# A change to a kernel

A Trainium2 kernel in Tile for eight cores. Each change is traced through the code before it is run; then its result is given, and at the end why.

## The inputs

From the reference program:

~~~python
D_MODEL = 1024
BATCH = 1
SEQ = 1024
DEPTH = 1
N_HEADS = 16
HEAD_DIM = 64
ATTN_WIDTH = N_HEADS * HEAD_DIM
KV_LATENT = 128
IDX_HEADS = 8
IDX_DIM = 64
TOPK_MAX = 256
Q_BLOCK = 128
RNN_WIDTH = 1024
RNN_BLOCKS = 16
RNN_BLOCK_DIM = RNN_WIDTH // RNN_BLOCKS
CONV_WIDTH = 4
LRU_C = 8.0
NORM_EPS = 1e-6
SPLITS = (ATTN_WIDTH, KV_LATENT, IDX_HEADS * IDX_DIM, IDX_DIM, IDX_HEADS, ATTN_WIDTH, RNN_WIDTH, RNN_WIDTH, 2 * D_MODEL)
IN_WIDTH = sum(SPLITS)
kernel_name = 'hybrid_dsa_rglru_gated_block'
_drawn_inputs = setup_float32
def setup_float32(seed: int = 0) -> dict:
    key = jax.random.key(0)
    ks = jax.random.split(key, 24)
    f32 = jnp.float32
    def nrm(k, shape, scale):
        return jax.random.normal(k, shape, f32) * scale
    u = jax.random.uniform(ks[20], (DEPTH, RNN_WIDTH), f32, minval=0.9, maxval=0.999)
    return {
        'x': jax.random.normal(ks[0], (BATCH, SEQ, D_MODEL), f32),
        'norm_gain': 1.0 + nrm(ks[1], (DEPTH, D_MODEL), 0.01),
        'w_in': nrm(ks[2], (DEPTH, D_MODEL, IN_WIDTH), D_MODEL ** -0.5),
        'b_merge': nrm(ks[3], (DEPTH, 2 * D_MODEL), 0.01),
        'kv_norm_gain': 1.0 + nrm(ks[4], (DEPTH, KV_LATENT), 0.01),
        'w_uk': nrm(ks[5], (DEPTH, N_HEADS, KV_LATENT, HEAD_DIM), KV_LATENT ** -0.5),
        'w_uv': nrm(ks[6], (DEPTH, N_HEADS, KV_LATENT, HEAD_DIM), KV_LATENT ** -0.5),
        'idx_ln_gain': 1.0 + nrm(ks[7], (DEPTH, IDX_DIM), 0.01),
        'idx_ln_bias': nrm(ks[8], (DEPTH, IDX_DIM), 0.01),
        'w_attn_proj': nrm(ks[9], (DEPTH, ATTN_WIDTH, D_MODEL), ATTN_WIDTH ** -0.5),
        'conv_w': nrm(ks[10], (DEPTH, CONV_WIDTH, RNN_WIDTH), CONV_WIDTH ** -0.5),
        'conv_b': nrm(ks[11], (DEPTH, RNN_WIDTH), 0.01),
        'w_rg_a': nrm(ks[12], (DEPTH, RNN_BLOCKS, RNN_BLOCK_DIM, RNN_BLOCK_DIM), RNN_BLOCK_DIM ** -0.5),
        'b_rg_a': nrm(ks[13], (DEPTH, RNN_WIDTH), 0.01),
        'w_rg_x': nrm(ks[14], (DEPTH, RNN_BLOCKS, RNN_BLOCK_DIM, RNN_BLOCK_DIM), RNN_BLOCK_DIM ** -0.5),
        'b_rg_x': nrm(ks[15], (DEPTH, RNN_WIDTH), 0.01),
        'lru_lambda': jnp.log(u) - jnp.log1p(-u),
        'w_rnn_proj': nrm(ks[16], (DEPTH, RNN_WIDTH, D_MODEL), RNN_WIDTH ** -0.5),
        'w_out': nrm(ks[17], (DEPTH, D_MODEL, D_MODEL), D_MODEL ** -0.5),
        'final_norm_gain': 1.0 + nrm(ks[18], (D_MODEL,), 0.01),
    }
def setup_float32(seed=0):
    import zlib
    import numpy as np
    out = dict(_drawn_inputs(seed))
    spreads = {}
    factors = {'norm_gain': 3.038,
     'b_merge': 25.393,
     'kv_norm_gain': 8.0,
     'idx_ln_gain': 4.535,
     'idx_ln_bias': 6.169,
     'conv_b': 8.0,
     'b_rg_a': 64.0,
     'b_rg_x': 64.0,
     'final_norm_gain': 33.701}
    for name, (base, spread) in spreads.items():
        noise = np.random.default_rng([zlib.crc32(name.encode()), seed]).standard_normal(out[name].shape)
        drawn = base * np.exp(spread * noise) if base else spread * noise
        out[name] = __import__('jax').numpy.asarray(drawn.astype(out[name].dtype))
    for name, factor in factors.items():
        out[name] = (out[name] * factor).astype(out[name].dtype)
    return out
def setup_inputs():
    return {k: jnp.asarray(v).astype(jnp.bfloat16) for k, v in setup_float32(0).items()}
~~~

## The kernel

This version passes the check below. Parts that the changes do not touch are left out, as marked.

~~~python
from statistics import NormalDist
import numpy as np
import concourse.bass as bass
import concourse.tile as tile
from concourse import mybir
from concourse.libnrt import (
    TRN2_NUM_CORES_PER_NODE,
    PhysicalAddress,
    get_dma_mask_from_physical,
    logical_to_physical_core_id,
)
from concourse.kernels.custom_comms.mesh import (
# ... lines 13 to 18 left out
BF = mybir.dt.bfloat16
F32 = mybir.dt.float32
HF = mybir.dt.float16
# ... lines 22 to 60 left out
def kernel(tc, ins, outs):
# ... lines 62 to 69 left out
    with ExitStack() as es:
        const = es.enter_context(tc.sbuf_pool(name="const", bufs=1))
        wp = es.enter_context(tc.sbuf_pool(name="wp", bufs=1))
        big = es.enter_context(tc.sbuf_pool(name="big", bufs=1))
        wk = es.enter_context(tc.sbuf_pool(name="wk", bufs=2))
        sm = es.enter_context(tc.sbuf_pool(name="sm", bufs=2))
        ps = es.enter_context(tc.psum_pool(name="ps", bufs=2))
        def psA(name):
            return ps.tile([128, 1024], F32, tag="A", bufs=2, name=name)
        def psB(name):
            return ps.tile([128, 512], F32, tag="B", bufs=4, name=name)
        def psT(name, dt=HF):
            return ps.tile([128, 8, 128], dt, tag="B", bufs=4, name=name)
# ... lines 83 to 85 left out
        nc.scalar.preload_act_table_set("natural_log_exp_and_others")
        rga = const.tile([128, 2, 128], BF, name="rga")
        nc.gpsimd.memset(rga[:], 0.0)
        wA = wp.tile([128, 8, NA], BF, tag="wA", name="wA")
        for c0, c1 in ((0, 128), (640, 712)):
            nc.sync.dma_start(out=wA[:, :, c0:c1], in_=w_in[:, :, OFF_A + c0:OFF_A + c1])
        xT = big.tile([128, 8, 1024], BF, tag="X16", name="xT")
        xo = const.tile([128, 1024], BF, name="xo")
        xa = []
        for i in range(4):
            t = big.tile([128, 2, 1024], BF, tag=f"p{i}", name=f"xp{i}")
            nc.sync.dma_start(out=t[:], in_=x[256 * i:256 * i + 256, :].rearrange("(a p) n -> p a n", p=128))
            xa += [t[:, 0, :], t[:, 1, :]]
            if i == 0:
                for b in range(2):
                    nc.sync.dma_start(out=xo[64 * b:64 * b + 64, :], in_=x[bass.ds(pid * 64 + 512 * b, 64), :])
        nc.sync.dma_start(out=wA[:, :, 128:640], in_=w_in[:, :, OFF_A + 128:OFF_A + 640])
        prow = const.tile([16, 128], BF, name="prow")
        prow2 = const.tile([16, 128], BF, name="prow2")
        nc.scalar.dma_start(out=prow[0:8, :], in_=ins["norm_gain"][0].rearrange("(k p) -> k p", p=128))
        gB = const.tile([128, 1024], BF, tag="gB", name="gB")
        nc.scalar.dma_start(out=gB[:], in_=ins["norm_gain"][0].partition_broadcast(128))
        def brow(name, ap, n):
            t = const.tile([128, n], BF, name=name)
            nc.scalar.dma_start(out=t[:], in_=ap.partition_broadcast(128))
            return t
        lngB = brow("lngB", ins["idx_ln_gain"][0], 64)
        lnbB = brow("lnbB", ins["idx_ln_bias"][0], 64)
        kvB = brow("kvB", ins["kv_norm_gain"][0], 128)
        tv = const.tile([128, 4], F32, name="tv")
        nc.gpsimd.dma_start(out=tv[:], in_=tvdram[bass.ds(pid * 128, 128), :])
        tvec = tv[:, 0:1]
        nc.gpsimd.dma_start(out=prow2[0:4, :], in_=ins["conv_w"][0])
        for n, key in enumerate(("conv_b", "b_rg_a", "b_rg_x", "lru_lambda")):
            nc.gpsimd.dma_start(out=prow2[4 + n:5 + n, :], in_=ins[key][0:1, :])
        wR = wp.tile([128, 2, 8, 128], BF, name="wR")
        nc.sync.dma_start(out=wR[:, 0], in_=w_in[:, :, bass.ds(pid * 128 + OFF_XR, 128)])
        nc.sync.dma_start(out=wR[:, 1], in_=w_in[:, :, bass.ds(pid * 128 + OFF_GR, 128)])
        for n, key in enumerate(("w_rg_a", "w_rg_x")):
            for b in range(2):
                nc.sync.dma_start(out=rga[64 * b:64 * b + 64, n, 64 * b:64 * b + 64], in_=ins[key][0, b])
        aug = const.tile([128, H + 1024], HF, name="aug")
        nc.sync.dma_start(out=aug[:], in_=cdram[:, :])
        bm4 = const.tile([128, 512], BF, name="bm4")
        for n in range(4):
            nc.sync.dma_start(out=bm4[32 * n:32 * n + 1, :], in_=ins["b_merge"][0:1, 512 * n:512 * n + 512])
        identb = const.tile([128, 128], BF, name="identb")
        with tc.high_priority():
            nc.vector.tensor_scalar(out=identb[:], in0=identf[:], scalar1=0.0, scalar2=None, op0=ALU.is_equal)
        id4 = const.tile([128, 128], BF, name="id4")
        nc.gpsimd.tensor_scalar(out=id4[:], in0=identb[:], scalar1=4.0, scalar2=None, op0=ALU.mult)
        ident = const.tile([128, 128], HF, name="ident")
        with tc.high_priority():
            nc.vector.tensor_scalar(out=ident[:], in0=identf[:], scalar1=0.0, scalar2=None, op0=ALU.is_equal)
        nc.vector.tensor_scalar(out=identf[:], in0=identf[:], scalar1=0.0, scalar2=None, op0=ALU.is_equal)
        eps = const.tile([128, 2], F32, name="eps")
        nc.vector.memset(eps[:, 0:1], 1e-6)
        nc.vector.memset(eps[:, 1:2], 1e-30)
        junk = big.tile([128, 1024], HF, name="junk")
        def rsq(out, in_, n, scale=1.0):
            t = sm.tile([128, 16], F32, tag="powt", name="powt")
            nc.scalar.activation(out=t[:, :n], in_=in_, func=AF.Ln, scale=scale, bias=eps[:, 0:1])
            nc.scalar.activation(out=out, in_=t[:, :n], func=AF.Exp, scale=-0.5)
        def rms_rows(src, name):
            ss = sm.tile([128, 1], F32, tag="ss", name=name + "ss")
            nc.scalar.activation(out=junk[:], in_=src, func=AF.Square, accum_out=ss[:])
            rs = sm.tile([128, 1], F32, tag="rs", name=name + "rs")
            rsq(rs[:], ss[:], 1, 1.0 / 1024)
            return rs
        cols = const.tile([128, 16], F32, name="cols")
        ppt = ps.tile([128, 8], BF, tag="A", name="ppt")
# ... lines 157 to 160 left out
        W = {}
        def wload(name, src):
            t = wp.tile([128, 8, 1024], BF, tag="W", bufs=4, name=name)
            nc.sync.dma_start(out=t[:], in_=src)
            W[name] = t
        wuk = wp.tile([128, 16, 64], BF, name="wuk")
# ... lines 167 to 169 left out
        wuv = wp.tile([128, 16, 64], BF, name="wuv")
# ... lines 171 to 173 left out
        fgB = const.tile([128, 1024], BF, tag="gB", name="fgB")
# ... lines 175 to 186 left out
        wRs = wp.tile([128, 2, 8, 128], HF, tag="wRs", name="wRs")
        wkv = wp.tile([128, 8, 256], HF, tag="wkv", name="wkv")
        wk32 = big.tile([128, 8, 64], F32, tag="f3", name="wk32")
        gkB = gk[:].unsqueeze(2)
        wkm = sm.tile([128, 8], F32, tag="wkm", name="wkm")
        def WK():
            nc.vector.tensor_tensor(out=wk32[:], in0=wA[:, :, 640:704], in1=gkB.to_broadcast([128, 8, 64]), op=ALU.mult)
            nc.vector.tensor_reduce(out=wkm[:], in_=wk32[:], axis=AX.X, op=ALU.add)
            nc.vector.tensor_scalar(out=wkm[:], in0=wkm[:], scalar1=-1.0 / 64, scalar2=None, op0=ALU.mult)
            nc.vector.tensor_tensor(out=wk32[:], in0=wk32[:], in1=wkm[:].unsqueeze(2).to_broadcast([128, 8, 64]), op=ALU.add)
# ... lines 197 to 200 left out
        def CBIAS():
# ... lines 202 to 207 left out
            nc.gpsimd.tensor_tensor(out=cbias[:], in0=cbias[:], in1=sio[:], op=ALU.add)
# ... lines 209 to 220 left out
        def COLS():
            ppt2 = ps.tile([128, 8], BF, tag="A", bufs=2, name="ppt2")
            nc.tensor.transpose(ppt2[:], prow2[0:8, :], identb[0:8, 0:8])
            nc.vector.tensor_copy(cols[:, 8:16], ppt2[:])
        def WRS():
            for n in range(2):
                nc.gpsimd.tensor_tensor(out=wRs[:, n], in0=wR[:, n],
# ... lines 228 to 233 left out
        def RMS():
            X["rs"] = rms_rows(xo[:], "o")
        def XN1():
            X["o"] = big.tile([128, 1024], F32, tag="f4", name="xn_o")
            nc.vector.scalar_tensor_tensor(out=X["o"][:], in0=xo[:], scalar=X["rs"][:, 0:1], in1=gB[:],
# ... lines 239 to 244 left out
        def OWT():
            for t, src, copy in ((xoT, X["h"], nc.scalar.copy), (xoTl, X["l"], nc.vector.tensor_copy)):
                pt = ps.tile([128, 8, 128], HF, tag="A", bufs=2, name="pto")
# ... lines 248 to 250 left out
        def TX(i, copy):
            pt = ps.tile([128, 8, 128], BF, tag="A", bufs=2, name=f"ptx{i}")
# ... lines 253 to 257 left out
        kn = big.tile([128, 8, 2, 2, 64], HF, tag="b2", name="kn")
        junk2 = wk.tile([128, 1024], BF, tag="rl", bufs=3, name="junk2")
# ... lines 260 to 271 left out
        def KM(j):
            pz = ps.tile([128, 2, 192], F32, tag="B", bufs=4, name=f"pz{j}")
# ... lines 274 to 280 left out
        def SQ(j):
            sq = wk.tile([128, 2, 192], F32, tag="rl", bufs=3, name=f"sq{j}")
            nc.scalar.activation(out=sq[:], in_=pzs[j][:], func=AF.Square)
            nc.vector.tensor_reduce(out=ssz[:, 2 * j:2 * j + 2, :], in_=sq[:].rearrange("p a (b c) -> p a b c", c=64),
                                    axis=AX.X, op=ALU.add)
        def KC(b):
            sl = slice(4 * b, 4 * b + 4)
            ez = sm.tile([128, 4], F32, tag="ez", name=f"ez{b}")
            nc.vector.tensor_scalar(out=ez[:], in0=ssx[:, sl], scalar1=WSC * WSC * 1e-6 / 1024,
                                    scalar2=WSC * WSC * 1e-12, op0=ALU.mult, op1=ALU.add)
            mz = sm.tile([128, 4, 2], F32, tag="mz", name=f"mz{b}")
            nc.vector.scalar_tensor_tensor(out=mz[:, :, 1], in0=ssz[:, sl, 2], scalar=1.0 / 64, in1=ez[:],
                                           op0=ALU.mult, op1=ALU.add)
            nc.vector.tensor_tensor(out=mz[:, :, 0], in0=ssz[:, sl, 0], in1=ssz[:, sl, 1], op=ALU.add)
            nc.vector.scalar_tensor_tensor(out=mz[:, :, 0], in0=mz[:, :, 0], scalar=1.0 / 128, in1=ez[:],
                                           op0=ALU.mult, op1=ALU.add)
            nc.scalar.activation(out=mz[:], in_=mz[:], func=AF.Ln)
            nc.scalar.activation(out=rck[:, sl, :], in_=mz[:], func=AF.Exp, scale=-0.5)
        def KC2(b):
            sl = slice(4 * b, 4 * b + 4)
# ... lines 301 to 305 left out
            nc.vector.tensor_tensor(out=k32[:], in0=k32[:], in1=lnbB[:].unsqueeze(1).to_broadcast([128, 4, 64]),
                                    op=ALU.add)
            kb = k32[:].unsqueeze(2).to_broadcast([128, 4, 2, 64])
            nc.scalar.copy(kn[:, sl, 0], kb)
            nc.vector.tensor_tensor(out=kn[:, sl, 1], in0=kb, in1=kn[:, sl, 0], op=ALU.subtract)
        def LAT(b):
            sl = slice(4 * b, 4 * b + 4)
            for j in range(4):
                i = 4 * b + j
                nc.scalar.activation(out=ctmp[:, i, :], in_=pzs[i // 2][:, i % 2, 0:128], func=AF.Copy,
                                     scale=rck[:, i, 0:1])
            nc.gpsimd.tensor_tensor(out=c_nat[:, sl, :], in0=ctmp[:, sl, :],
                                    in1=kvB[:].unsqueeze(1).to_broadcast([128, 4, 128]), op=ALU.mult)
        def KT(b):
            ptk = ps.tile([128, 2, 4, 128], HF, tag="A", name=f"ptk{b}")
            for n in range(2):
                for j in range(4):
                    nc.tensor.transpose(ptk[:, n, j, :], kn[:, 4 * b + j, n].rearrange("p a b -> p (a b)"), ident[:])
            for n in range(2):
                (nc.scalar.copy if n else nc.vector.tensor_copy)(
                    kT[n][:, 512 * b:512 * b + 512], ptk[:, n].rearrange("p a b -> p (a b)"))
# ... lines 327 to 329 left out
                nc.tensor.transpose(ptc[:, j, :], c_nat[:, j, :], ident[:])
            nc.scalar.copy(cT[:], ptc[:].rearrange("p a b -> p (a b)"))
        qih = const.tile([128, 4, 128], HF, name="qih")
        qil = const.tile([128, 4, 128], HF, name="qil")
        wi = const.tile([128, 8], F32, name="wi")
        def QI():
            pq = psA("pqi")
            for m in range(4):
                for k in range(8):
                    st = wA[:, k, 128 + m * 128:256 + m * 128]
                    nc.tensor.matmul(pq[:, m * 128:(m + 1) * 128], st, xoT[:, k, :], start=k == 0, stop=False)
                    nc.tensor.matmul(pq[:, m * 128:(m + 1) * 128], st, xoTl[:, k, :], start=False, stop=k == 7)
            for k in range(8):
                nc.tensor.matmul(pq[:, 512:520], xoT[:, k, :], wA[:, k, 704:712], start=k == 0, stop=k == 7)
            return pq
        def QIE(pq):
            nc.scalar.copy(qih[:].rearrange("p a b -> p (a b)"), pq[:, 0:512])
            nc.vector.tensor_copy(wi[:], pq[:, 512:520])
            nc.vector.tensor_tensor(out=qil[:].rearrange("p a b -> p (a b)"), in0=pq[:, 0:512],
                                    in1=qih[:].rearrange("p a b -> p (a b)"), op=ALU.subtract)
        sc = const.tile([128, 1024], F32, name="sc")
        def SC(hf, jp):
            sl = slice(512 * hf, 512 * hf + 512)
            pr = psA(f"pr{jp}{hf}")
            for q_, k_, first, last in ((qih, 0, True, False), (qih, 1, False, False), (qil, 0, False, True)):
                for u in range(2):
                    o = 64 * u
                    nc.tensor.matmul(pr[:, 512 * u:512 * u + 512], q_[o:o + 64, jp, :], kT[k_][o:o + 64, sl],
# ... lines 358 to 364 stand in the diff
        ukT = const.tile([128, 8, 128], BF, name="ukT")
        qT = const.tile([128, 8, 128], HF, tag="xoTl", name="qT")
        ql = const.tile([128, 2, H, 64], HF, name="ql")
        def UK():
            pt = psT("pt_uk", BF)
            for m in range(8):
                nc.tensor.transpose(pt[:, m, :], wuk[:, 2 * m:2 * m + 2, :].rearrange("p a d -> p (a d)"), identb[:])
            nc.scalar.copy(ukT[:], pt[:])
        def QQ(g):
            pq = psB(f"pq{g}")
            for m in range(4):
                for k in range(8):
                    nc.tensor.matmul(pq[:, m * 128:(m + 1) * 128],
                                     W["q"][:, k, (4 * g + m) * 128:(4 * g + m + 1) * 128], xoT[:, k, :],
                                     start=k == 0, stop=k == 7)
            nc.scalar.copy(qT[:, 4 * g:4 * g + 4, :].rearrange("p a b -> p (a b)"), pq[:])
        def QL(g):
            pq = psA(f"pl{g}")
            for m in range(8):
                h = 8 * g + m
                o = 64 * (h % 2)
                c0 = (m % 2) * 512 + (m // 2) * 128
                nc.tensor.matmul(pq[:, c0:c0 + 128], ukT[o:o + 64, h // 2, :], qT[o:o + 64, h // 2, :],
                                 start=True, stop=True)
            for half in range(2):
                nc.scalar.mul(ql[:, half, 8 * g:8 * g + 8, :].rearrange("p (a b) t -> p b a t", b=2),
                              pq[:].rearrange("p (b a t) -> p b a t", b=2, a=4)[:, :, :, 64 * half:64 * half + 64], 0.125)
        nsp = const.tile([128, 2], F32, name="nsp")
        hb = const.tile([128, 2], F32, name="hb")
        rsx = const.tile([128, 8], F32, name="rsx")
        def RP():
            ab = sm.tile([128, 1], F32, tag="ab", name="ab")
            nc.scalar.activation(out=ab[:], in_=cols[:, 15:16], func=AF.Abs)
            nc.scalar.activation(out=ab[:], in_=ab[:], func=AF.Exp, scale=-1.0)
            nc.scalar.activation(out=ab[:], in_=ab[:], func=AF.Ln, bias=1.0)
            rl_ = sm.tile([128, 1], F32, tag="rl_", name="rl_")
            nc.gpsimd.tensor_scalar(out=rl_[:], in0=cols[:, 15:16], scalar1=-1.0, scalar2=0.0, op0=ALU.mult, op1=ALU.max)
            nc.gpsimd.tensor_tensor(out=ab[:], in0=ab[:], in1=rl_[:], op=ALU.add)
            nc.gpsimd.tensor_scalar(out=nsp[:, 0:1], in0=ab[:], scalar1=-4.0, scalar2=None, op0=ALU.mult)
            nc.gpsimd.tensor_scalar(out=nsp[:, 1:2], in0=ab[:], scalar1=4.0, scalar2=None, op0=ALU.mult)
            nc.gpsimd.tensor_scalar(out=hb[:], in0=cols[:, 13:15], scalar1=0.5, scalar2=None, op0=ALU.mult)
        def big32(tag, name):
            return big.tile([128, 1024], F32, tag=tag, name=name)
        late = wp.tile([128, 8 * NA], HF, tag="wA", name="late")
        olT = late[:, 0:2048].rearrange("p (a b) -> p a b", a=H)
        xc = late[:, 2048:3072]
        sg = late[:, 3072:4096]
        og = late[:, 4096:5120]
        dcw = late[:, 5120:5632].rearrange("p (a b) -> p a b", a=4)
        R = {}
        def ROWS():
            rsq(rsx[:], ssx[:], 8, 1.0 / 1024)
            dr = big.tile([128, 8, 128], HF, tag="b1", name="dr")
            nc.gpsimd.tensor_tensor(out=dr[:], in0=ident[:].unsqueeze(1).to_broadcast([128, 8, 128]),
                                    in1=rsx[:].unsqueeze(2).to_broadcast([128, 8, 128]), op=ALU.mult)
            nc.gpsimd.tensor_tensor(out=dcw, in0=ident[:].unsqueeze(1).to_broadcast([128, 4, 128]),
                                    in1=cols[:, 8:12].unsqueeze(2).to_broadcast([128, 4, 128]), op=ALU.mult)
            R["dr"] = dr
        def PRB():
            prb = psA("prb")
            for i in range(8):
                nc.tensor.matmul(prb[:, i * 128:(i + 1) * 128], onesm[:], R["dr"][:, i, :], start=True, stop=True)
            R["rB"] = big32("f3", "rB")
            nc.scalar.copy(R["rB"][:], prb[:])
        prx = {}
        def PRX(n, q):
            hf, k0 = q // 4, 2 * (q % 4)
            if k0 == 0:
                prx[n, hf] = psB(f"prx{n}{hf}")
            for k in range(k0, k0 + 2):
                nc.tensor.matmul(prx[n, hf][:], wRs[:, n, k, :], xT[:, k, hf * 512:(hf + 1) * 512],
                                 start=k == 0, stop=k == 7)
        def PRXE(n, hf):
            if hf == 0:
                R["ev", n] = big32(f"f{n}", f"ev{n}")
            nc.scalar.copy(R["ev", n][:, 512 * hf:512 * hf + 512], prx[n, hf][:])
        def PRM(n):
            ev = R["ev", n]
            if n == 0:
                xr = big.tile([128, 1028], HF, tag="p1", name="xr")
                nc.gpsimd.memset(xr[:, 0:4], 0.0)
                R["xr"], dst = xr, xr[:, 4:1028]
            else:
                R["gr"] = big32("p2", "gr")
                dst = R["gr"][:]
            nc.gpsimd.tensor_tensor(out=dst, in0=ev[:], in1=R["rB"][:], op=ALU.mult)
        def CONV():
            pc = psA("pconv")
            for hf in range(2):
                for n in range(4):
                    nc.tensor.matmul(pc[:, hf * 512:(hf + 1) * 512], dcw[:, n, :],
                                     R["xr"][:, hf * 512 + n + 1:hf * 512 + n + 513], start=n == 0, stop=n == 3)
            nc.scalar.activation(out=xc, in_=pc[:], func=AF.Identity, bias=cols[:, 12:13])
# ... lines 458 to 470 stand in the diff
            nc.scalar.activation(out=tl[:], in_=tr[:], func=AF.Tanh, scale=nsp[:, 1:2], bias=nsp[:, 1:2])
# ... lines 472 to 490 stand in the diff
                                         op0=ALU.mult, op1=ALU.add)
            hg = big.tile([128, 8, 2, 64], HF, tag="p1", name="hg")
            for hf in range(2):
                nc.gpsimd.tensor_tensor(
                    out=hg[:, :, hf, :], in0=hs[:, hf * 512:(hf + 1) * 512].rearrange("p (a b) -> p a b", a=8),
                    in1=R["tg"][:, hf * 512:(hf + 1) * 512].rearrange("p (a b) -> p a b", a=8), op=ALU.mult)
            hgo = R["hgo"] = const.tile([128, 8, 128], HF, tag="kT0", name="hgo")
            tile_mesh_alltoall_device(tc, hgo[:], hg[:].rearrange("p a b c -> p a (b c)"), replica_groups=GROUPS)
        gm = wp.tile([128, 2048], HF, tag="wkv", name="gm")
        def GM(hf):
            pg = psB(f"pm{hf}")
            nc.tensor.matmul(pg[:], onesm[32 * hf:32 * hf + 1, :], bm4[32 * hf:32 * hf + 1, :], start=True, stop=False)
            wm = W["m0"] if hf < 2 else W["m1"]
            for k in range(8):
                nc.tensor.matmul(pg[:], xoT[:, k, :], wm[:, k, (hf % 2) * 512:(hf % 2 + 1) * 512],
                                 start=False, stop=k == 7)
            R["gm", hf] = pg
        def GMT(hf):
            nc.scalar.activation(out=gm[:, hf * 512:(hf + 1) * 512], in_=R["gm", hf][:], func=AF.Tanh, scale=0.5)
        def GA(hf):
            pg = R["ga", hf] = psB(f"pg{hf}")
            for k in range(8):
                nc.tensor.matmul(pg[:], xoT[:, k, :], W["g"][:, k, hf * 512:(hf + 1) * 512], start=k == 0, stop=k == 7)
            if hf == 0:
                R["th"] = big.tile([128, 2, 512], F32, tag="b2", name="thg")
            nc.scalar.activation(out=R["th"][:, hf], in_=pg[:], func=AF.Tanh, scale=0.5)
        def GAE(hf):
            nc.vector.scalar_tensor_tensor(out=sg[:, hf * 512:(hf + 1) * 512], in0=R["th"][:, hf], scalar=1.0,
                                           in1=R["ga", hf][:], op0=ALU.add, op1=ALU.mult)
# ... lines 520 to 522 left out
        def GUESS1():
            bst = const.tile([128, 6], F32, name="bst")
            mv = R["mv"] = const.tile([128, 2], F32, name="mv")
            sd = R["sd"] = const.tile([128, 1], F32, name="sd")
# ... lines 527 to 529 left out
        def GUESS2():
            sd = R["sd"]
            nc.scalar.activation(out=sd[:], in_=sd[:], func=AF.Ln, bias=eps[:, 1:2])
            nc.scalar.activation(out=sd[:], in_=sd[:], func=AF.Exp, scale=0.5)
        def GUESS3():
            mv, sd = R["mv"], R["sd"]
            nc.vector.scalar_tensor_tensor(out=M[:, 0:1], in0=tv[:, 1:2], scalar=sd[:, 0:1], in1=mv[:, 0:1],
                                           op0=ALU.mult, op1=ALU.add)
# ... lines 538 to 540 left out
            nc.gpsimd.tensor_tensor(out=S[:, 2:3], in0=mv[:, 0:1], in1=sd[:], op=ALU.add)
            nc.gpsimd.tensor_scalar(out=S[:, 1:2], in0=tvec, scalar1=1.0, scalar2=KMAX + 1.0, op0=ALU.add, op1=ALU.max)
# ... lines 543 to 550 left out
        XSQ(0)
        XN2()
        TX(3, A)
        CBIAS()
        XSQ(1)
        KM(0)
        SQ(0)
        TX(4, V)
        TX(5, A)
        XSQ(3)
        KM(1)
        XSQ(2)
        SQ(1)
        TX(6, V)
        TX(7, A)
        KM(2)
        KC(0)
        OWT()
        XSQ(6)
        XSQ(4)
        KM(3)
        KC2(0)
        CONSTS()
        WRS()
        SQ(2)
        XSQ(5)
        XSQ(7)
        pq = QI()
# ... lines 579 to 599 stand in the diff
        PRXE(0, 0)
        GUESS2()
# ... lines 602 to 607 stand in the diff
        PRX(0, 7)
        PRXE(0, 1)
        PRB()
        PRM(0)
        junkf = big.tile([128, 1024], F32, tag="f4", name="junkf")
        for it in range(N_COUNT):
            nc.vector.tensor_scalar(out=junkf[:], in0=sc[:], scalar1=M[:, 0:1], scalar2=None, op0=ALU.is_ge,
                                    op1=ALU.add, accum_out=M[:, 1:2])
            mk = sm.tile([128, 4], mybir.dt.uint32, tag="mk", name=f"mk{it}")
            nc.vector.scalar_tensor_tensor(out=mk[:], in0=sgn[:], scalar=M[:, 1:2], in1=thr[:],
                                           op0=ALU.mult, op1=ALU.is_ge)
            nc.vector.copy_predicated(S[:].rearrange("p (a b) -> p a b", a=2), mk[:].rearrange("p (a b) -> p a b", a=2),
                                      M[:].unsqueeze(1).to_broadcast([128, 2, 2]))
            if it == N_COUNT - 1:
                break
            if it == 0:
                dm = sm.tile([128, 1], F32, tag="dm", name="dm")
                nc.vector.scalar_tensor_tensor(out=dm[:], in0=M[:, 1:2], scalar=0.5 - KMAX, in1=slp[:],
                                               op0=ALU.add, op1=ALU.mult)
                nc.vector.tensor_tensor(out=M[:, 0:1], in0=M[:, 0:1], in1=dm[:], op=ALU.add)
            else:
                D = sm.tile([128, 2], F32, tag="D", name=f"D{it}")
                q_ = sm.tile([128, 1], F32, tag="q_", name=f"q_{it}")
                nc.vector.tensor_tensor(out=D[:], in0=S[:, 0:2], in1=S[:, 2:4], op=ALU.subtract)
                nc.vector.reciprocal(q_[:], D[:, 1:2])
                nc.vector.scalar_tensor_tensor(out=q_[:], in0=S[:, 1:2], scalar=0.5 - KMAX, in1=q_[:],
                                               op0=ALU.add, op1=ALU.mult)
                nc.vector.scalar_tensor_tensor(out=M[:, 0:1], in0=q_[:], scalar=D[:, 0:1], in1=S[:, 0:1],
# ... lines 636 to 639 left out
        nc.vector.memset(zero[:], 0.0)
        E = const.tile([128, 2], F32, name="E")
        nc.vector.tensor_scalar(out=E[:, 0:1], in0=S[:, 1:2], scalar1=-float(KMAX), scalar2=None, op0=ALU.add)
        nc.vector.tensor_scalar(out=E[:, 1:2], in0=S[:, 3:4], scalar1=-1.0, scalar2=KMAX - 1.0, op0=ALU.mult, op1=ALU.add)
        isl = const.tile([128, 1], mybir.dt.uint32, name="isl")
        nc.vector.tensor_tensor(out=isl[:], in0=E[:, 0:1], in1=E[:, 1:2], op=ALU.is_le)
        sg_ = const.tile([128, 1], F32, name="sg_")
        nc.vector.tensor_scalar(out=sg_[:], in0=isl[:], scalar1=-2.0, scalar2=1.0, op0=ALU.mult, op1=ALU.add)
        nc.vector.copy_predicated(E[:, 1:2], isl[:], E[:, 0:1])
        nc.vector.copy_predicated(S[:, 2:3], isl[:], S[:, 0:1])
        nc.vector.copy_predicated(S[:, 2:3], few[:], zero[:])
        dv = big.tile([128, 1024], F32, tag="f5", name="dv")
        nc.vector.tensor_scalar(out=dv[:], in0=sc[:], scalar1=S[:, 2:3], scalar2=sg_[:, 0:1],
                                op0=ALU.subtract, op1=ALU.mult)
        nc.vector.scalar_tensor_tensor(out=dv[:], in0=dv[:], scalar=-1e8, in1=dv[:], op0=ALU.mult, op1=ALU.min)
        v8 = const.tile([128, 8], F32, name="v8")
        nc.vector.max(v8[:], dv[:])
        oh = const.tile([128, 8], F32, name="oh")
        nc.vector.tensor_scalar(out=E[:, 1:2], in0=E[:, 1:2], scalar1=7.0, scalar2=None, op0=ALU.min)
        nc.vector.scalar_tensor_tensor(out=oh[:], in0=io8[:], scalar=E[:, 1:2], in1=v8[:], op0=ALU.is_equal, op1=ALU.mult)
        tau = const.tile([128, 1], F32, name="tau")
        nc.vector.tensor_reduce(out=tau[:], in_=oh[:], axis=AX.X, op=ALU.add)
        nc.vector.tensor_tensor(out=tau[:], in0=tau[:], in1=sg_[:], op=ALU.mult)
        nc.vector.copy_predicated(tau[:], few[:], lowm[:])
        mk01 = big.tile([128, 1024], HF, tag="b0", name="mk01")
        nc.vector.tensor_scalar(out=mk01[:], in0=sc[:], scalar1=S[:, 2:3], scalar2=tau[:, 0:1],
                                op0=ALU.subtract, op1=ALU.is_lt)
        RP()
# ... lines 668 to 684 stand in the diff
        pT2 = big.tile([128, 2, 12, 2, 128], HF, tag="X16", name="pT2")
        ogT = const.tile([128, 8, 128], HF, tag="kT1", name="ogT")
        nlm = [0]
        def logits(pl, hf, h, col, half, grp):
            a = 32 * grp
            nc.tensor.matmul(pl[:, hf * 512:hf * 512 + 512],
                             augL[a:a + 2, h:h + 2, :].rearrange("p a b -> p (a b)"),
                             aug[a:a + 2, H + col:H + col + 512], start=True, stop=False)
        def products(pl, hf, h, col, half):
            nc.tensor.matmul(pl[:, hf * 512:hf * 512 + 512], ql[:, half, h:h + 2, :].rearrange("p a b -> p (a b)"),
                             cT[:, col:col + 512], start=False, stop=True)
        def softmax_part(pl, lo_, n, mask, g, half, u, lm, p):
            nc.vector.tensor_tensor_reduce(out=lm[:, lo_:lo_ + n], in0=pl[:, lo_:lo_ + n], in1=mask, scale=-1.0,
                                           scalar=3.0e38, op0=ALU.add, op1=ALU.min,
                                           accum_out=nmax[:, g, half, u:u + 1])
            nc.scalar.activation(out=p[:, lo_:lo_ + n], in_=lm[:, lo_:lo_ + n], func=AF.Exp, scale=-1.0,
                                 bias=nmax[:, g, half, u:u + 1], accum_out=sums[:, g, half, u:u + 1])
        def new_lm(name):
            nlm[0] += 1
            return (big.tile([128, 1024], F32, tag=f"f{4 + nlm[0] % 2}", name="lm" + name),
                    wk.tile([128, 1024], HF, tag="rl", bufs=3, name="p" + name))
        live = {}
        def LG(n):
            g, c = divmod(n, 3)
            pl = psA(f"lg{n}")
            r = 2 * (n % 2)
            if c == 0:
                args = [(u, 4 * g + 2 * u, 0, 0) for u in range(2)]
# ... lines 713 to 735 left out
        def EV(n):
# ... lines 737 to 739 left out
            if c == 0:
                dst, src = pT[:, 0:4], pt[:].rearrange("p (u b) t -> p b u t", u=2)
            else:
                dst, src = pT[:, 4:12, c - 1], pt[:]
            (nc.scalar.copy if c == 1 else nc.vector.tensor_copy)(dst, src)
        def PV(g):
            pT = pT2[:, g % 2]
            po = psB(f"po{g}")
# ... lines 748 to 758 left out
        def SUMS(g):
            pr = ps.tile([128, 2, 2], F32, tag="B", bufs=4, name=f"prs{g}")
# ... lines 761 to 771 left out
        def UV(g):
            pov = ps.tile([128, 256], F32, tag="B", bufs=4, name=f"pov{g}")
# ... lines 774 to 776 left out
            live["pov", g] = pov
        def UVE(g):
            nc.vector.tensor_tensor(out=og[:, 256 * g:256 * g + 256], in0=live.pop(("pov", g))[:],
                                    in1=live.pop(("sgr", g))[:].rearrange("p h d -> p (h d)"), op=ALU.mult)
        def OT(g):
            pt = ps.tile([128, 2, 128], HF, tag="B", bufs=4, name=f"pto{g}")
            for m in range(2):
                nc.tensor.transpose(pt[:, m, :], og[:, 256 * g + 128 * m:256 * g + 128 * m + 128], ident[:])
            live["pto", g] = pt
        def OTE(g):
            nc.vector.tensor_copy(ogT[:, 2 * g:2 * g + 2, :], live.pop(("pto", g))[:])
        yr = big.tile([128, 1024], F32, tag="f1", name="yr")
        def rnn_proj(hf):
            sl = slice(512 * hf, 512 * hf + 512)
            py = psB(f"pyr{hf}")
            for k in range(8):
                nc.tensor.matmul(py[:], R["hgo"][:, k, :], W["rp"][:, k, sl], start=k == 0, stop=k == 7)
            live["pyr", hf] = py
        def rnn_gate(hf):
            sl = slice(512 * hf, 512 * hf + 512)
            py = live.pop(("pyr", hf))
            nc.vector.scalar_tensor_tensor(out=yr[:, sl], in0=gm[:, 1024 + 512 * hf:1536 + 512 * hf], scalar=1.0,
                                           in1=py[:], op0=ALU.add, op1=ALU.mult)
        pya = []
        def attn_proj(ks):
            if not pya:
                pya.append(psA("pya"))
            for hf in range(2):
# ... lines 805 to 813 stand in the diff
        fill[14].append((attn_proj, range(0, 4)))
        fill[16].append((attn_proj, range(4, 6)))
        LG(0)
        LG(1)
        GM(0)
        GMT(0)
        mA = big.tile([128, 512], F32, tag="b1", name="mA")
        mB = big.tile([128, 1024], F32, tag="p0", name="mB")
        for n, (dst, half, sl) in enumerate(((mA[:], 0, slice(0, 512)), (mB[:, 0:512], 1, slice(0, 512)),
                                             (mB[:, 512:1024], 1, slice(512, 1024)))):
            pm = psB(f"pmask{n}")
            nc.tensor.matmul(pm[:], sel[:, half].rearrange("p a b -> p (a b)"), mk01[:, sl], start=True, stop=True)
            if n == 2:
                nc.vector.tensor_scalar(out=dst, in0=pm[:], scalar1=NEG, scalar2=None, op0=ALU.mult)
            else:
                nc.scalar.mul(dst, pm[:], NEG)
        for n in range(20):
            if 2 <= n + 1 < 12:
                LG(n + 1)
            if n < 12:
                SM(n)
            if 1 <= n <= 12:
                TR(n - 1)
            if 2 <= n <= 13:
                EV(n - 2)
            for f, *a in fill.get(n, ()):
                f(*a)
        every_ = wp.tile([128, 2, 8, 512], BF, tag="W", bufs=4, name="every")
        every = [every_[:, hf] for hf in range(2)]
# ... lines 843 to 849 stand in the diff
        ya = big.tile([128, 1024], F32, tag="f2", name="ya")
        mixed = big.tile([128, 1024], HF, tag="b0", name="mixed")
        mxT = big.tile([128, 8, 128], HF, tag="b1", name="mxT")
        pf = psA("pf")
        for hf in range(2):
            nc.tensor.matmul(pf[:, hf * 512:(hf + 1) * 512], id4[:], xo[:, hf * 512:(hf + 1) * 512], start=True, stop=False)
        for c in range(5):
            if c < 4:
                sl = slice(256 * c, 256 * c + 256)
                nc.vector.scalar_tensor_tensor(out=ya[:, sl], in0=gm[:, sl], scalar=1.0, in1=py[:, sl],
                                               op0=ALU.add, op1=ALU.mult)
                nc.vector.scalar_tensor_tensor(out=mixed[:, sl], in0=yr[:, sl], scalar=0.5, in1=ya[:, sl],
                                               op0=ALU.mult, op1=ALU.add)
                pt = ps.tile([128, 2, 128], HF, tag="B", bufs=4, name=f"ptm{c}")
                for k in range(2):
                    nc.tensor.transpose(pt[:, k, :], mixed[:, 256 * c + k * 128:256 * c + (k + 1) * 128], ident[:])
                nc.scalar.copy(mxT[:, 2 * c:2 * c + 2, :], pt[:])
            if c:
                for hf in range(2):
                    for k in range(2 * c - 2, 2 * c):
                        nc.tensor.matmul(pf[:, hf * 512:(hf + 1) * 512], mxT[:, k, :],
                                         W["wo"][:, k, hf * 512:(hf + 1) * 512], start=False, stop=k == 7)
        nc.scalar.activation(out=junk[:, 0:512], in_=pf[:, 0:512], func=AF.Square, accum_out=ssf[:, 0:1])
        nc.vector.tensor_scalar(out=ssf[:, 2:3], in0=ssf[:, 0:1], scalar1=1.0 / 1024, scalar2=16e-6, op0=ALU.mult, op1=ALU.add)
        nc.scalar.activation(out=junk[:, 512:1024], in_=pf[:, 512:1024], func=AF.Square, accum_out=ssf[:, 1:2])
        rf = const.tile([128, 1], F32, name="rf")
        nc.scalar.activation(out=ssf[:, 1:2], in_=ssf[:, 1:2], func=AF.Ln, scale=1.0 / 1024, bias=ssf[:, 2:3])
        nc.scalar.activation(out=rf[:], in_=ssf[:, 1:2], func=AF.Exp, scale=-0.5)
        yo = big.tile([128, 2, 512], BF, tag="b0", name="yo")
        for hf in range(2):
            sl = slice(512 * hf, 512 * hf + 512)
            nc.vector.scalar_tensor_tensor(out=yo[:, hf], in0=pf[:, sl], scalar=rf[:, 0:1], in1=fgB[:, sl],
# ... lines 882 to 897 left out
        for hf in range(2):
            for half in range(2):
                nc.sync.dma_start(out=ov[half][:, :, 512 * hf:512 * hf + 512], in_=every[hf][64 * half:64 * half + 64])
~~~

## The check

Each version is built for the chip and then run in the instruction-level simulator with its race detector on. The run must end, and the outputs must be finite and agree with the reference within bounds. A version can fail by a data race, a semaphore race, a deadlock, NaN or inf, wrong values, a read of memory that it has not written, or a refusal by the build. The simulator fills memory that was never written with NaN and refuses most reads of bytes that still belong to an earlier tile. Tile gives a tile its slot at its first write; tiles of one tag take their slots in the order in which the code first writes them, while other ready work may be reordered; a deadlock over slots is found when the kernel is built.

## Change 1, to the kernel above

~~~diff
--- before.py
+++ after.py
@@ -358,7 +358,7 @@
                                      start=first, stop=last)
             for u in range(2):
                 j = 2 * jp + u
-                rl = wk.tile([128, 512], F32, tag="rs", bufs=2, name=f"rl{j}{hf}")
+                rl = wk.tile([128, 512], F32, tag="rl" if u else "rs", bufs=3 if u else 2, name=f"rl{j}{hf}")
                 nc.scalar.activation(out=rl[:], in_=pr[:, 512 * u:512 * u + 512], func=AF.Relu)
                 nc.vector.scalar_tensor_tensor(out=sc[:, sl], in0=rl[:], scalar=wi[:, j:j + 1],
                                                in1=(sc if j else cbias)[:, sl], op0=ALU.mult, op1=ALU.add)
@@ -458,13 +458,16 @@
         def RG():
             R["tr"], R["ti"] = big32("f0", "tr"), big32("f1", "ti")
             for n, dst in enumerate((R["tr"], R["ti"])):
-                pg = psA(f"prg{n}")
                 for hf in range(2):
-                    nc.tensor.matmul(pg[:, hf * 512:(hf + 1) * 512], rga[:, n, :], xc[:, hf * 512:(hf + 1) * 512],
-                                     start=True, stop=True)
-                nc.scalar.activation(out=dst[:], in_=pg[:], func=AF.Tanh, scale=0.5, bias=hb[:, n:n + 1])
+                    sl = slice(hf * 512, (hf + 1) * 512)
+                    pg = psB(f"prg{n}{hf}")
+                    nc.tensor.matmul(pg[:], rga[:, n, :], xc[:, sl], start=True, stop=True)
+                    nc.scalar.activation(out=dst[:, sl], in_=pg[:], func=AF.Tanh, scale=0.5, bias=hb[:, n:n + 1])
         def REC1():
-            tr, ti, gr = R["tr"], R["ti"], R["gr"]
+            tr, ti = R["tr"], R["ti"]
+            xi = R["xi"] = big32("p3", "xi")
+            nc.gpsimd.tensor_tensor(out=xi[:], in0=ti[:], in1=xc, op=ALU.mult)
+            nc.gpsimd.tensor_tensor(out=xi[:], in0=xi[:], in1=xc, op=ALU.add)
             av = R["av"] = big32("f2", "av")
             nc.scalar.activation(out=av[:], in_=tr[:], func=AF.Exp, scale=nsp[:, 0:1], bias=nsp[:, 0:1])
             tl = R["tl"] = big32("f3", "tl")
@@ -472,19 +475,18 @@
             nc.scalar.activation(out=tr[:], in_=av[:], func=AF.Square)
             nc.gpsimd.tensor_tensor(out=tr[:], in0=tr[:], in1=tl[:], op=ALU.mult)
             nc.gpsimd.tensor_tensor(out=tl[:], in0=tr[:], in1=tl[:], op=ALU.add)
-            xi = R["xi"] = tr
-            nc.gpsimd.tensor_tensor(out=xi[:], in0=ti[:], in1=xc, op=ALU.mult)
-            nc.gpsimd.tensor_tensor(out=xi[:], in0=xi[:], in1=xc, op=ALU.add)
+        def TG():
+            gr, tg = R["gr"], R["tr"]
+            R["tg"] = tg
+            nc.scalar.activation(out=tg[:], in_=gr[:], func=AF.Tanh, scale=0.5)
+            nc.gpsimd.tensor_tensor(out=tg[:], in0=tg[:], in1=gr[:], op=ALU.mult)
+            nc.gpsimd.tensor_tensor(out=tg[:], in0=tg[:], in1=gr[:], op=ALU.add)
         def REC2():
-            tl, xi, gr = R["tl"], R["xi"], R["gr"]
-            tg = R["tg"] = big32("p3", "tg")
-            nc.scalar.activation(out=tg[:], in_=gr[:], func=AF.Tanh, scale=0.5)
+            tl, xi = R["tl"], R["xi"]
             nc.scalar.preload_act_table_set("natural_log_exp_and_others")
             nc.scalar.activation(out=tl[:], in_=tl[:], func=AF.Ln, bias=eps[:, 1:2])
             nc.scalar.activation(out=tl[:], in_=tl[:], func=AF.Exp, scale=0.5)
             nc.gpsimd.tensor_tensor(out=xi[:], in0=xi[:], in1=tl[:], op=ALU.mult)
-            nc.gpsimd.tensor_tensor(out=tg[:], in0=tg[:], in1=gr[:], op=ALU.mult)
-            nc.gpsimd.tensor_tensor(out=tg[:], in0=tg[:], in1=gr[:], op=ALU.add)
         def SCAN():
             hs = R["ti"]
             nc.vector.tensor_tensor_scan(out=hs[:], data0=R["av"][:], data1=R["xi"][:], initial=0.0,
@@ -579,21 +581,20 @@
         SQ(3)
         KC(1)
         KT(0)
+        QIE(pq)
         KC2(1)
-        QIE(pq)
-        KT(1)
         SC(0, 0)
         LAT(0)
         SC(0, 1)
+        KT(1)
         SC(0, 2)
+        COLS()
         LAT(1)
+        PRX(0, 0)
         SC(0, 3)
-        COLS()
-        ROWS()
-        PRX(0, 0)
         PRX(0, 1)
+        PRX(0, 2)
         SC(1, 0)
-        PRX(0, 2)
         PRX(0, 3)
         GUESS1()
         SC(1, 1)
@@ -602,6 +603,7 @@
         PRX(0, 4)
         PRX(0, 5)
         SC(1, 2)
+        ROWS()
         GUESS3()
         PRX(0, 6)
         SC(1, 3)
@@ -668,17 +670,17 @@
         CT()
         UK()
         QQ(0)
+        CONV()
         QQ(1)
-        CONV()
+        RG()
         QL(0)
         QL(1)
+        REC1()
         for q in range(8):
             PRX(1, q)
             if q % 4 == 3:
                 PRXE(1, q // 4)
         PRM(1)
-        RG()
-        REC1()
         sums = const.tile([128, 4, 2, 2], F32, name="sums")
         nmax = const.tile([128, 4, 2, 2], F32, name="nmax")
         rsum = const.tile([128, 4, 4], F32, name="rsum")
@@ -805,9 +807,9 @@
                 for k in ks:
                     nc.tensor.matmul(pya[0][:, hf * 512:(hf + 1) * 512], ogT[:, k, :],
                                      W["ap"][:, k, hf * 512:(hf + 1) * 512], start=k == 0, stop=k == 7)
-        fill = {0: [(REC2,), (GM, 1)], 1: [(GMT, 1), (GM, 2)], 2: [(GMT, 2), (GM, 3)], 3: [(GMT, 3), (SCAN,), (GA, 0)],
-                4: [(GA, 1)], 5: [(GAE, 0), (GAE, 1)], 9: [(rnn_proj, 0)], 10: [(rnn_gate, 0)], 12: [(rnn_proj, 1)],
-                13: [(rnn_gate, 1)]}
+        fill = {0: [(TG,), (GM, 1)], 1: [(GMT, 1), (GM, 2)], 2: [(GMT, 2), (GM, 3)], 3: [(GMT, 3), (GA, 0)],
+                4: [(GA, 1)], 5: [(REC2,), (GAE, 0), (GAE, 1)], 6: [(SCAN,)], 10: [(rnn_proj, 0)], 11: [(rnn_gate, 0)],
+                12: [(rnn_proj, 1)], 13: [(rnn_gate, 1)]}
         for g in range(4):
             for d, f in ((4, SUMS), (5, SUMSE), (5, PV), (6, PVE), (7, UV), (8, UVE), (9, OT), (10, OTE)):
                 fill.setdefault(3 * g + d, []).append((f, g))
@@ -843,7 +845,6 @@
         for hf in range(2):
             nc.gpsimd.memset(every[hf], 0.0)
         cc = es.enter_context(tc.collective(replica_groups=GROUPS, shared_outs=[every_[:]], sems=2))
-        nc.scalar.preload_act_table_set("natural_log_exp_and_others")
         ssf = const.tile([128, 3], F32, name="ssf")
         attn_proj(range(6, 8))
         py = pya[0]
~~~

### Trace

1. The hunks, in order.
 - SC: the odd-`u` tile `rl` moves from tag "rs" (2 slots) to tag "rl" (3 slots) of pool `wk`.
 - RG: one `psA` tile per gate becomes two `psB` tiles, and the activation runs per 512-column half.
 - REC1: `xi` leaves `tr` for its own tile on tag "p3" and is computed first. `gr` is no longer taken there.
 - TG is new: `tg` is `tr` (tag "f0") instead of a tile on "p3". REC2 loses the `tg` work.
 - Score section: QIE, KT(1), COLS, ROWS and the PRX(0, q) calls are reordered.
 - After QQ(0): CONV moves ahead of QQ(1), and RG and REC1 move ahead of the PRX(1, q)/PRXE(1, hf)/PRM(1) loop.
 - `fill`: TG at 0, REC2 at 5, SCAN at 6, rnn_proj(0) at 10, rnn_gate(0) at 11.
 - Tail: one `preload_act_table_set` is removed.

2. SC: does the "rl" slot hold the tile? Printed users of "rl" are `junk2` [128,1024] BF (2048 bytes per partition), `sq` [128,384] F32 (1536) and the softmax `p` [128,1024] HF (2048). `rl` [128,512] F32 is 2048, so the slot does not grow. Each `rl` is written by one activation and read by the next `scalar_tensor_tensor`. The sums into `sc` still run j = 0, 1, 2 and so on, so `cbias` enters only at j = 0. Closed by `in1=(sc if j else cbias)[:, sl]`.

3. RG halves: for n=0, hf=0 the matmul fills `pg` [128,512] F32, which is 2048 bytes, one bank. hf=1 uses another tile of tag "B". Four tiles share four slots, and each is drained by its own Tanh into `dst[:, sl]`. With `start=True, stop=True` nothing accumulates across matmuls. Inputs: `xc` comes from CONV, `hb` from RP, which is called just before CT, and `rga` from its DMAs. These operands are legal.

4. Score section: does anything read before its writer?
 - SC(0, 0) to SC(0, 2) read `kT[..]` columns 0 to 511, which KT(0) writes. KT(1) now follows SC(0, 1) and still precedes SC(1, 0), the first reader of 512 to 1023.
 - QIE(pq) precedes SC(0, 0), so `qih`, `qil` and `wi` are written.
 - COLS precedes ROWS, which reads `cols[:, 8:12]`. ROWS precedes PRB, which reads `R["dr"]`, and it precedes CONV, which reads `dcw`.
 - ROWS makes the first write of `late` (tag "wA"). The printed readers of `wA`, in QI and WK, come earlier.
 - PRX(0, 0) opens a "B" tile after LAT(1), the last printed reader of the `pzs` tiles, so four slots are enough there.
 These moves stand on the printed lines.

5. CONV ahead of QQ(1): it reads `R["xr"]`, written by PRM(0), which is called right after PRB and before the counting loop. Names and data exist. Its `psA` tile is drained by the Identity activation in the same function.

6. REC1 ahead of the PRX(1) loop: which single-slot tags does it now take early? Pool `big` has `bufs=1`. The first writes after the change come in this code order:
 - RG: `R["tr"]` on "f0" and `R["ti"]` on "f1".
 - REC1: `xi` on "p3", `av` on "f2", `tl` on "f3".
 - PRXE(1, 0): `R["ev", n] = big32(f"f{n}", f"ev{n}")` with n = 1, so `ev1` is on "f1".
 - PRM(1): `gr` on "p2", from `in0=ev[:], in1=R["rB"][:]`.

7. Question: can `tr` have "f0"? The earlier tenant is `ev0`, last read by PRM(0), which comes before RG. Yes. Can `xi` have "p3"? The printed earlier tenant is `xp3`, an input tile consumed in the first phase. Yes, so far as the printed lines show.

8. Question: can `ev1` have "f1"? The tenant ahead of it is now `ti`. Its accessors are the RG Tanh writes, the two `xi` products' first operand `ti[:]`, then SCAN through `hs = R["ti"]`: the scan writes `out=hs[:]`, and the `hg` products read `in0=hs[...]`. The slot is freed only after both `hg` products, hf = 0 and hf = 1. Those also read `in1=R["tg"][...]`.

9. Where `tg` comes from: TG sets `R["tg"] = tg` with `tg = R["tr"]`, and writes it by `nc.scalar.activation(out=tg[:], in_=gr[:], func=AF.Tanh, scale=0.5)`. `gr` is written by PRM(1) from `ev1`. `ev1` is written by `nc.scalar.copy(R["ev", n][:, ...], prx[n, hf][:])`, and that first write must take the "f1" slot.
 The chain is: `ev1` write waits for release of `ti`; that release waits for `hg`; `hg` waits for TG; TG waits for `gr`; `gr` waits for the `ev1` write. It closes on itself.

10. Could reordering break the circle? Only if `ev1` took "f1" before `ti`. Tiles of one tag are first written in code order, and RG is now called before the PRX(1) loop, so `ti` goes first. More buffers would also break it, but `big` has one and `big32` passes no `bufs`. A second tile `hs` would free `ti` early, but SCAN still takes `R["ti"]`. In the old order PRXE(1) and PRM(1) ran before RG, so `ev1` was finished when `ti` asked for the slot. The circle is therefore new and independent of the schedule.

11. A second look at "f3": `tl` follows `rB`, whose last reader is PRM(1), now later in the code than the first write of `tl`. By itself that only delays `tl` until PRM(1), which could still be issued earlier as other ready work. But PRM(1) needs `ev1`, so `tl` hangs too, and with it REC2 and the scan, which also hold `ti`. This is a second circle through the same edge.

12. Remaining places.
 - TG reuses `tr` after REC1's product `tr*tl` and the sum into `tl`. Tile tracks that write-after-read, and `xi` no longer aliases `tr`, so values would hold.
 - `fill` puts REC2 at 5 before SCAN at 6, and SCAN before rnn_proj(0) at 10, so `R["hgo"]` exists by name.
 - The removed preload only names a table set; the Trainium skill's ScalarE page says a compiler pass places a load before every activation that needs one, and no semaphore wait is printed with it.

13. Weighing: the moves in the score section, the RG halves, the "rl" tag and the new `tg` all hold on the printed lines. The reorder of RG ahead of PRXE(1, 0) gives "f1" to `ti` while `ti`'s release depends on `ev1`, which needs that same slot. It is certain on every schedule and is found when the kernel is built, before any value is computed. The forecast is a deadlock over slots.

Verdict before the run: it deadlocks (chance of passing: 3 in 100).

### Result

The version deadlocked.

~~~text
concourse.bass_interp.DeadlockException: Deadlock detected!
Tile rp_205 (needed by I-206, InstDMACopy from kernel.py::164) is waiting for a slot of tag 'W' of pool 'wp' (bufs=4); all of that tag's slots are held by ap_203, g_193, m0_197, m1_199.
Tile tl_1060 (needed by I-1061, InstActivation from kernel.py::474) is waiting for a slot of tag 'f3' of pool 'big' (bufs=1); all of that tag's slots are held by rB_836.
Tile pmask1_1120 (needed by I-1121, InstMatmult from kernel.py::827) is waiting for a slot of tag 'B' of pool 'ps' (bufs=4); all of that tag's slots are held by pm0_1104, pmask0_1117, prx10_1065, prx11_1076.
If the tiles on a line above must be live at the same time, raise bufs= for their tag or give some of them another tag.
Core 0, ins I-208, InstDMACopy from kernel.py::164 deadlocked waiting for instruction I-206, InstDMACopy from kernel.py::164 to start in instruction I-208
Core 0, ins I-1062, InstActivation from kernel.py::475 deadlocked waiting for instruction I-1061, InstActivation from kernel.py::474 to complete in instruction I-1062
Core 0, ins I-1063, InstTensorTensor from kernel.py::476 deadlocked waiting for instruction I-1061, InstActivation from kernel.py::474 to complete in instruction I-1063
Core 0, ins I-1063, InstTensorTensor from kernel.py::476 deadlocked waiting for instruction I-1062, InstActivation from kernel.py::475 to complete in instruction I-1063
Core 0, ins I-1064, InstTensorTensor from kernel.py::477 deadlocked waiting for instruction I-1063, InstTensorTensor from kernel.py::476 to complete in instruction I-1064
Core 0, ins I-1064, InstTensorTensor from kernel.py::477 deadlocked waiting for instruction I-1061, InstActivation from kernel.py::474 to complete in instruction I-1064
Core 0, ins I-1075, InstTensorCopy from kernel.py::440 deadlocked waiting for instruction I-1062, InstActivation from kernel.py::475 to start in instruction I-1075
[cut]
~~~

## Trying a fix

Steps 9 and 11 found it: `tl_1060` waits on 'f3' for `rB_836`, and I-1075, the first `ev1` copy, waits behind I-1062. The repair takes `ev1` off "f1" and writes `tl` after PRM(1); the "p2" slot of `gr` serves without extra space.

~~~diff
--- before.py
+++ after.py
@@ -437,5 +437,5 @@
         def PRXE(n, hf):
             if hf == 0:
-                R["ev", n] = big32(f"f{n}", f"ev{n}")
+                R["ev", n] = big32("p2" if n else "f0", f"ev{n}")
             nc.scalar.copy(R["ev", n][:, 512 * hf:512 * hf + 512], prx[n, hf][:])
         def PRM(n):
@@ -446,5 +446,5 @@
                 R["xr"], dst = xr, xr[:, 4:1028]
             else:
-                R["gr"] = big32("p2", "gr")
+                R["gr"] = ev
                 dst = R["gr"][:]
             nc.gpsimd.tensor_tensor(out=dst, in0=ev[:], in1=R["rB"][:], op=ALU.mult)
@@ -471,4 +471,6 @@
             av = R["av"] = big32("f2", "av")
             nc.scalar.activation(out=av[:], in_=tr[:], func=AF.Exp, scale=nsp[:, 0:1], bias=nsp[:, 0:1])
+        def RECT():
+            tr, av = R["tr"], R["av"]
             tl = R["tl"] = big32("f3", "tl")
             nc.scalar.activation(out=tl[:], in_=tr[:], func=AF.Tanh, scale=nsp[:, 1:2], bias=nsp[:, 1:2])
@@ -682,4 +684,5 @@
                 PRXE(1, q // 4)
         PRM(1)
+        RECT()
         sums = const.tile([128, 4, 2, 2], F32, name="sums")
         nmax = const.tile([128, 4, 2, 2], F32, name="nmax")
~~~

PRM(1) now multiplies in place on "p2", so its input no longer needs the slot of `ti`, and `rB` is finished before `tl` asks for "f3". RG, `xi` and `av` stay early. No tag grows. The new risk is the earlier first write on "p2", where the left-out readers of the earlier tenant are likely finished, and some later fault that the deadlock hid, in the moved fill entries or the tag "B" traffic. Those drains need no later matmul, so a pass is likely. Chance of passing: 80 in 100.

The patched version passed the check.

The pass confirms that the build no longer stops with both edits in; the patched version was not run on a chip. It cures the fault. What it gives up is the early place of REC1 from `tl` on, which now follows PRM(1). The "p2" hunks and the RECT hunks were not run apart, so neither part is proven alone. The try says that steps 9 and 11 found the fault, but step 9 describes the circle on "f1"; only step 11 names the slot in the message, and it gives that wait a wrong reason. That earlier tenants of "p2" were finished rested on left-out lines.

## Why change 1 failed

A slot is taken at the first write and freed after the last use of its tile. I-1061, the first write of `tl`, waits for `rB` to leave "f3". The last reader of `rB` is PRM(1), on another engine, and it needs `ev1`. The first copy into `ev1`, I-1075, runs on the engine of I-1061 and waits for I-1062 to start, and I-1062 waits for I-1061. So the first write of `tl` waits for a reader that depends on work held behind that write. The line for tag "B" follows from this, since `prx10` is emptied by the held copies into `ev1`.

In the kernel before the change `tl` also had "f3", but PRM(1) was called before RG and REC1, so `rB` was already read. PRXE(1, 0) had likewise written `ev1` on "f1", and PRM(1) had read it, before `ti` asked for that slot.

On a chip. The build stops while the instructions are being ordered, so no program exists and nothing reaches a chip.

The trace in hindsight. Steps 6, 9 and 10 hold for the circle on "f1", but that circle, of `ti` and `ev1`, is not the one printed; step 11 names the slot that is. Step 11 is false in two phrases: "By itself that only delays `tl` until PRM(1), which could still be issued earlier as other ready work", and "through the same edge". The first copy into `ev1` is held behind the write of `tl`, so "f3" closes a circle without "f1". The "f1" circle follows from the code, since `ti` is held through `hg`, but alone it was not run. The patched version has neither. Steps 4 and 7 rested on left-out lines for the readers of `wA`, `pzs` and `xp3`; no printed wait names those tiles. Step 8 misstates one detail: only the first `xi` product has `in0=ti[:]`; the second has `in0=xi[:]`. The release of `ti` still comes after the `hg` products, so this does not change the outcome.

To carry over. When a block moves ahead of another, list for each single-slot tag the old tenant's last use, and check whether that use depends on the new tenant's first write, be it through data, through another slot or through an instruction held behind that write on its engine.
